# A change to a kernel

A Trainium2 kernel in Tile. Each change is traced through the code before it is run; then its result is given, and at the end why.

## The inputs

From the reference program:

~~~python
D_MODEL = 1024
BATCH = 1
SEQ = 512
DEPTH = 2
N_MIXERS = 4
EPS = 1e-6
Q_BLOCK = 128
D_FF = 4 * D_MODEL
DSA_HEADS = 8
DSA_HEAD_DIM = D_MODEL // DSA_HEADS
IDX_HEADS = 8
IDX_DIM = 64
TOPK_MAX = 256
DSA_IN = 3 * D_MODEL + IDX_HEADS * IDX_DIM + IDX_DIM + IDX_HEADS
CONV_WIDTH = 31
MLA_HEADS = 16
MLA_Q_LORA = 384
MLA_KV_LORA = 256
MLA_NOPE = 64
MLA_ROPE = 32
MLA_V = 64
ROPE_THETA = 10000.0
MLA_IN = MLA_Q_LORA + MLA_KV_LORA + MLA_ROPE
GDN_HEADS = 8
GDN_DK = 128
GDN_DV = 128
GDN_CONV = 4
GDN_CHUNK = 64
GDN_HK = GDN_HEADS * GDN_DK
GDN_HV = GDN_HEADS * GDN_DV
GDN_IN = 2 * GDN_HK + 2 * GDN_HV + 2 * GDN_HEADS
kernel_name = 'hybrid_dsa_conformer_mla_gdn_trunk'
_first_inputs = setup_inputs
_narrow_inputs = setup_inputs
~~~

The reference program's inputs, by name, type and shape:

~~~text
x: float32 [1, 512, 1024]
norm_mix_g: float32 [2, 1024]
norm_mlp_g: float32 [2, 1024]
final_g: float32 [1024]
mlp_w1: float32 [2, 1024, 4096]
mlp_w2: float32 [2, 4096, 1024]
dsa_w_in: float32 [1, 1024, 3656]
dsa_idx_k_g: float32 [1, 64]
dsa_idx_k_b: float32 [1, 64]
dsa_w_out: float32 [1, 1024, 1024]
conv_w_pw1: float32 [1, 1024, 2048]
conv_b_pw1: float32 [1, 2048]
conv_w_dw: float32 [1, 31, 1024]
conv_b_dw: float32 [1, 1024]
conv_ln_g: float32 [1, 1024]
conv_ln_b: float32 [1, 1024]
conv_w_pw2: float32 [1, 1024, 1024]
conv_b_pw2: float32 [1, 1024]
mla_w_in: float32 [0, 1024, 672]
mla_q_norm_g: float32 [0, 384]
mla_w_uq: float32 [0, 384, 1536]
mla_kv_norm_g: float32 [0, 256]
mla_w_ukv: float32 [0, 256, 2048]
mla_w_out: float32 [0, 1024, 1024]
gdn_w_in: float32 [0, 1024, 4112]
gdn_conv_w: float32 [0, 4, 3072]
gdn_a_log: float32 [0, 8]
gdn_dt_bias: float32 [0, 8]
gdn_o_norm_g: float32 [0, 128]
gdn_w_out: float32 [0, 1024, 1024]
~~~

## The kernel

This version passes the check below. Parts that the changes do not touch are left out, as marked.

~~~python
import math
from contextlib import ExitStack
import concourse.bass as bass
import concourse.tile as tile
from concourse import mybir
from concourse.masks import make_identity
from concourse._compat import with_exitstack
F32 = mybir.dt.float32
F32R = mybir.dt.float32r
AF = mybir.ActivationFunctionType
OP = mybir.AluOpType
PSUM = bass.MemoryType.PSUM
P = 128
S = 512
D = 1024
KC = D // P
NB = S // P
DFF = 4096
H = 8
IH = 8
ID = 64
TOPK = 128
TAPS = 31
PAD = TAPS - 1
EPS = 1e-6
# ... lines 26 to 38 stand in the diff
    tc: tile.TileContext,
    x, norm_mix_g, norm_mlp_g, final_g, mlp_w1, mlp_w2,
    dsa_w_in, dsa_idx_k_g, dsa_idx_k_b, dsa_w_out,
    conv_w_pw1, conv_b_pw1, conv_w_dw, conv_b_dw, conv_ln_g, conv_ln_b, conv_w_pw2, conv_b_pw2,
    out,
):
    nc = tc.nc
    const = ctx.enter_context(tc.tile_pool(name="const", bufs=1))
    resid = ctx.enter_context(tc.tile_pool(name="resid", bufs=1))
    wraw = ctx.enter_context(tc.tile_pool(name="wraw", bufs=2))
    tmp = ctx.enter_context(tc.tile_pool(name="tmp", bufs=3))
    acc = ctx.enter_context(tc.tile_pool(name="acc", bufs=4, space=PSUM))
    def rows(w):
        return w.rearrange("(k p) c -> p k c", p=P)
    def load(w, k0, kn, c0, cn):
        t = wraw.tile([P, kn, cn], F32, tag="wraw", name="wraw")
        nc.sync.dma_start(t, rows(w)[:, k0:k0 + kn, c0:c0 + cn])
        return t
    wsplit = []
    def split(src, eng=None, pool=None, tag="w", bufs=None):
        a, b = src.shape[1], src.shape[2]
        hi = (pool or wsplit[-1]).tile([P, a, b], F32R, tag=tag + "hi", name=tag + "hi", bufs=bufs)
        lo = (pool or wsplit[-1]).tile([P, a, b], F32R, tag=tag + "lo", name=tag + "lo", bufs=bufs)
        nc.scalar.activation(hi, src, AF.Copy)
        (eng or nc.vector).tensor_sub(lo, src, hi.bitcast(F32))
        return hi, lo
    def mm3(ps, wh, wl, xh, xl, start, stop):
        nc.tensor.matmul(ps, wh, xh, start=start, stop=False)
        nc.tensor.matmul(ps, wh, xl, start=False, stop=False)
# ... lines 68 to 79 stand in the diff
                        if half not in raws:
                            if len(raws) > 1:
# ... lines 82 to 94 stand in the diff
    ones = const.tile([P, P], F32, name="ones")
# ... lines 96 to 101 stand in the diff
                            pattern=[[-1, P]], channel_multiplier=1)
    mhalf = const.tile([P, 8], F32, name="mhalf")
    nc.gpsimd.memset(mhalf, -0.5)
    pm0 = const.tile([P, 2 * KC], F32, name="pm0")
    pv = const.tile([P, P], F32, name="pv")
    cw = const.tile([P, KC, TAPS], F32, name="cw")
    hT = [resid.tile([P, S], F32, name=f"hT{c}") for c in range(KC)]
    ghi = [resid.tile([P, S], F32R, name=f"ghi{c}") for c in range(KC)]
    glo = [resid.tile([P, S], F32R, name=f"glo{c}") for c in range(KC)]
    g2 = list(zip(ghi, glo))
    vecs = {}
    def vec(name, c=0):
        if name == "mix":
            return pm0[:, c:c + 1]
        return pv[:, vecs[name] + c:vecs[name] + c + 1]
    def scaled(c, g, src=None, cs=slice(0, S)):
        src = hT[c][:, cs] if src is None else src
        nc.scalar.activation(ghi[c][:, cs], src, AF.Copy, scale=g)
        nc.vector.scalar_tensor_tensor(glo[c][:, cs], src, g, ghi[c][:, cs].bitcast(F32),
                                       op0=OP.mult, op1=OP.subtract)
    def inv_root(ps, n, scale, name):
        v = tmp.tile([P, 8], F32, tag="small", name="v")
        nc.vector.tensor_scalar(v[:, :n], ps, scale, EPS, op0=OP.mult, op1=OP.add)
        r = tmp.tile([P, 8], F32, tag=name, name=name, bufs=1)
        nc.gpsimd.tensor_tensor(r[:, :n], v[:, :n], mhalf[:, :n], op=OP.pow)
        return r[:, :n]
    def broadcast(cols, n, ps):
        dg = tmp.tile([P, NB, P], F32, tag="sq", name="diag")
        for b in range(n):
            nc.vector.tensor_scalar(dg[:, b, :], ident, cols[:, b:b + 1], None, op0=OP.mult)
            nc.tensor.matmul(ps[:, b * P:(b + 1) * P], ones, dg[:, b, :], start=True, stop=True)
        t = tmp.tile([P, S], F32, tag="rmsb", name="rmsb", bufs=1)
        nc.scalar.activation(t[:, :n * P], ps[:, :n * P], AF.Copy)
        return t
    def rms_start():
        return [tmp.tile([P, S], F32, tag="ss", name="ss", bufs=1), {}]
    def rms_add(st, c, cs=slice(0, S)):
        sq = tmp.tile([P, S], F32, tag="sq", name="sq")
        nc.scalar.activation(sq[:, cs], hT[c][:, cs], AF.Square)
        ss, seen = st
        if cs.start not in seen:
            seen[cs.start] = sq
        elif seen[cs.start] is not None:
            nc.gpsimd.tensor_add(ss[:, cs], seen[cs.start][:, cs], sq[:, cs])
# ... lines 146 to 153 stand in the diff
    w_in = dsa_w_in[0]
    with tc.tile_pool(name="wsplit_att", bufs=5) as ws, \
            tc.tile_pool(name="att", bufs=1) as att, \
            tc.tile_pool(name="att_ps", bufs=2, space=PSUM) as att_ps:
        wsplit.append(ws)
        def lg():
            return att_ps.tile([P, S], F32, tag="lg", name="lg")
        def misc():
            return att_ps.tile([P, S], F32, tag="misc", name="misc")
        nkw = ID + IH
        ki_h = att.tile([P, S], F32R, name="ki_h")
        ki_l = att.tile([P, S], F32R, name="ki_l")
        wi = att.tile([P, NB, IH], F32, name="wi")
        score = [None] + [att.tile([P, (i + 1) * P], F32, name=f"score{i}") for i in range(1, NB)]
        def ev():
            return att.tile([P, S], F32, tag="ev", name="ev", bufs=3)
        with tc.tile_pool(name="setup", bufs=1) as setup:
            warm = setup.tile([P, 8], F32, name="warm")
            nc.scalar.activation(warm, mhalf, AF.Copy)
            vm = setup.tile([2 * KC, P], F32, name="vm")
# ... lines 174 to 177 left out
            for i in range(4):
                xs.append(setup.tile([P, NB, 2 * P], F32, name=f"xs{i}"))
                nc.sync.dma_start(xs[i], xv[:, :, i * 2 * P:(i + 1) * 2 * P])
                xw.append(setup.tile([P, 2, nx], F32, name=f"xw{i}"))
                nc.scalar.dma_start(xw[i], rows(w_in)[:, 2 * i:2 * i + 2, 3 * D:])
# ... lines 183 to 190 left out
            for name, a in (("mlp", norm_mlp_g), ("bpw1", conv_b_pw1), ("bdw", conv_b_dw), ("lng", conv_ln_g),
                            ("lnb", conv_ln_b), ("bpw2", conv_b_pw2)):
# ... lines 193 to 196 left out
            cwr = setup.tile([TAPS, D], F32, name="cwr")
            nc.sync.dma_start(cwr, conv_w_dw[0])
            pm_ps = misc()
            nc.tensor.transpose(pm_ps[:, :2 * KC], vm, ident[:2 * KC, :2 * KC])
            nc.vector.tensor_copy(pm0, pm_ps[:, :2 * KC])
            k_ps, q_ps = bank(), [bank(), bank()]
            def stream(k):
                hi, lo = split(xw[k // 2][:, k % 2:k % 2 + 1, 2 * P:], nc.gpsimd, setup, "xw", 2)
                hi, lo = hi[:, 0, :], lo[:, 0, :]
                first, last = k == 0, k == KC - 1
                mm3(k_ps[:nkw], hi[:, 2 * P:], lo[:, 2 * P:], ghi[k], glo[k], first, last)
                for j in range(2):
                    js = slice(j * P, (j + 1) * P)
                    mm3(q_ps[j][:, P:], hi[:, js], lo[:, js], ghi[k][:, P:], glo[k][:, P:], first, last)
            for c in range(KC):
                ps = misc()
                for b in range(NB):
                    nc.tensor.transpose(ps[:, b * P:(b + 1) * P],
                                        xs[c // 2][:, b, (c % 2) * P:(c % 2 + 1) * P], ident)
                scaled(c, vec("mix", c), ps)
                if c % 2:
                    nc.scalar.activation(hT[c], ps, AF.Copy)
                else:
                    nc.vector.tensor_copy(hT[c], ps)
# ... lines 221 to 229 left out
            for i in range(4):
                for b in range(NB):
                    sq = tmp.tile([P, S], F32, tag="sq", name="sq")
# ... lines 233 to 252 left out
            for b in range(NB):
                nc.vector.tensor_scalar(kc[:, b, :], kt[:, b, :ID], mu[:, b:b + 1], None, op0=OP.subtract)
            ksq = setup.tile([P, NB, ID], F32, tag="ksq", name="ksq")
            nc.vector.tensor_mul(ksq, kc, kc)
            var = setup.tile([P, NB], F32, tag="var", name="var")
            nc.vector.reduce_sum(var, ksq, axis=mybir.AxisListType.X)
            kr = inv_root(var, NB, 1.0 / ID, "kr")
            kn = ev().rearrange("p (b r d) -> p b r d", b=NB, r=2)
            kn_ps = misc()
            for b in range(NB):
                for r in range(2):
                    nc.vector.tensor_scalar(kn[:, b, r, :], kc[:, b, :], kr[:, b:b + 1], None, op0=OP.mult)
                nc.tensor.transpose(kn_ps[:, b * P:(b + 1) * P], kn[:, b].rearrange("p a d -> p (a d)"), ident)
            kif = ev()
            nc.vector.tensor_scalar(kif, kn_ps, vec("ikg"), vec("ikb"), op0=OP.mult, op1=OP.add)
            nc.scalar.activation(ki_h, kif, AF.Copy)
            nc.vector.tensor_sub(ki_l, kif, ki_h.bitcast(F32))
            def q_rest(j):
                q_ps.append(bank())
                for k2 in range(0, KC, 2):
                    hi, lo = split(xw[k2 // 2][:, :, (j - 2) * P:(j - 1) * P], None, setup, "xv", 2)
                    for z in range(2):
                        k = k2 + z
                        mm3(q_ps[j][:, P:], hi[:, z, :], lo[:, z, :], ghi[k][:, P:], glo[k][:, P:],
                            k == 0, k == KC - 1)
            q_rest(2)
            q_rest(3)
            cps = misc()
            for c in range(KC):
                nc.tensor.transpose(cps[:, c * 32:c * 32 + TAPS], cwr[:, c * P:(c + 1) * P], ident[:TAPS, :TAPS])
            nc.vector.tensor_copy(cw, cps[:, :KC * 32].rearrange("p (c t) -> p c t", t=32)[:, :, :TAPS])
        def evac2(ps, th, tl, cs=slice(0, S), eng=nc.vector):
            f = ev()[:, cs]
            nc.vector.tensor_mul(f, ps[:, cs], rrow[:, cs])
            nc.scalar.activation(th, f, AF.Copy)
            eng.tensor_sub(tl, f, th.bitcast(F32))
        with tc.tile_pool(name="heads", bufs=1) as heads:
            vps, vh, vl, v3, v_raw = [], [], [], [], []
            def v_part(half, ks):
                for k in ks:
                    if k == 0:
                        vps[:] = [bank(f"vps{b}") for b in range(NB)]
                    if k % 4 == 0:
                        v_raw[:] = [load(w_in, k, 4, 2 * D + half * S, S)]
                    hi, lo = split(v_raw[0][:, k % 4:k % 4 + 1, :], nc.gpsimd)
                    for b in range(NB):
                        tb = slice(b * P, (b + 1) * P)
                        mm3(vps[b], ghi[k][:, tb], glo[k][:, tb], hi[:, 0, :], lo[:, 0, :], k == 0, k == KC - 1)
            def v_end():
                vh.clear()
                vl.clear()
                v3.clear()
                for b in range(NB):
                    if b == NB - 1:
                        f = heads.tile([P, S], F32, tag="v3", name="v3")
                        nc.scalar.activation(f, vps[b], AF.Copy, scale=rcol[:, b:b + 1])
                        v3.append(f)
                        continue
                    f = ev()
                    nc.scalar.activation(f, vps[b], AF.Copy, scale=rcol[:, b:b + 1])
                    th = heads.tile([P, S], F32R, tag=f"vh{b}", name="vh")
                    tl = heads.tile([P, S], F32R, tag=f"vl{b}", name="vl")
                    nc.scalar.activation(th, f, AF.Copy)
                    nc.vector.tensor_sub(tl, f, th.bitcast(F32))
                    vh.append(th)
                    vl.append(tl)
            qk = {}
            pr = {"k": proj(w_in[:, D:2 * D], g2, eng=nc.gpsimd), "q": proj(w_in[:, :D], g2, eng=nc.gpsimd)}
            def slot(kind, h, part):
# ... lines 322 to 328 stand in the diff
                for j in range(IH // 2):
                    qh = idx.tile([P, S - P], F32R, tag="qh", name="qh", bufs=4)
                    ql = idx.tile([P, S - P], F32R, tag="ql", name="ql", bufs=4)
                    evac2(q_ps[j], qh, ql, slice(P, S))
                    qi.append((qh, ql))
                def scores(j):
                    qh, ql = qi[j]
                    for i in range(1, NB):
                        n = (i + 1) * P
                        for r in range(2):
                            h = (2 * j + r + IH // 2) % IH
                            rp = slice(r * ID, (r + 1) * ID)
                            q = slice((i - 1) * P, i * P)
                            sp = lg()
                            mm3(sp[:, :n], qh[rp, q], ql[rp, q], ki_h[rp, :n], ki_l[rp, :n], True, True)
                            w = wi[:, i, h:h + 1]
                            if j + r == 0:
                                nc.vector.tensor_scalar(score[i], sp[:, :n], 0.0, w, op0=OP.max, op1=OP.mult)
                            else:
                                rl = idx.tile([P, S], F32, tag="rl", name="rl", bufs=2)
                                nc.scalar.activation(rl[:, :n], sp[:, :n], AF.Relu)
                                nc.vector.scalar_tensor_tensor(score[i], rl[:, :n], w, score[i],
                                                               op0=OP.mult, op1=OP.add)
                def topk(rounds):
                    for _ in rounds:
                        m8s = []
                        for i in range(1, NB):
                            m8s.append(att.tile([P, 8], F32, tag=f"m8{i}", name="m8", bufs=2))
# ... lines 357 to 366 left out
                v_part(0, range(3, KC))
# ... lines 368 to 370 left out
                ahead = [(kind, 2 * z + r) for z in range(2) for kind in "kq" for r in range(2)]
                for r in range(0, TOPK // 8, 2):
                    qk_block(*ahead[r // 2])
                    topk(range(r, r + 2))
                for i in range(1, NB):
                    nc.vector.tensor_scalar(score[i], score[i], CUT, NEG, op0=OP.is_gt, op1=OP.mult)
                bias = [tri] + score[1:]
            with tc.tile_pool(name="att_p", bufs=2) as att_p:
                probs, oT = {}, {}
                def soft(h):
                    kh, kl = qk["k", h]
# ... lines 382 to 385 left out
                    for i in range(NB):
                        n = (i + 1) * P
                        q = slice(i * P, n)
                        lp = lg()
                        nw = max(n, 2 * P)
                        mm3(lp[:, :nw], qh[:, q], ql[:, q], kh[:, :nw], kl[:, :nw], True, True)
                        pt = att_p.tile([P, n], F32, tag=f"p{i}", name="p")
                        nc.vector.tensor_tensor_reduce(pt, lp[:, :n], bias[i], op0=OP.add, op1=OP.min,
                                                       scale=-(P ** -0.5), scalar=3.0e38, accum_out=nm[:, i:i + 1])
                        nc.scalar.activation(pt, pt, AF.Exp, bias=nm[:, i:i + 1], scale=-1.0,
                                             accum_out=sm[:, i:i + 1])
                        pm.append(pt)
# ... lines 398 to 402 left out
                def apply(h):
# ... lines 404 to 406 left out
                    for j in range(NB):
# ... lines 408 to 411 left out
                        if j < NB - 1:
                            th = att_p.tile([P, n], F32R, tag=f"pth{j}", name="pth", bufs=1)
                            tl = att_p.tile([P, n], F32R, tag=f"ptl{j}", name="ptl", bufs=1)
                            nc.scalar.activation(th, tp[:, :n], AF.Copy)
                            nc.vector.tensor_sub(tl, tp[:, :n], th.bitcast(F32))
                            mm3(op[:, j * P:], vh[j][:, hc], vl[j][:, hc], th, tl, j == 0, False)
                        else:
                            tf = att_p.tile([P, n], F32, tag="ptf", name="ptf", bufs=1)
                            nc.scalar.activation(tf, tp[:, :n], AF.Copy)
                            nc.tensor.matmul(op[:, j * P:], v3[0][:, hc], tf, start=False, stop=True)
                    if h < 4:
                        th = heads.tile([P, S], F32R, name=f"oh{h}")
                        tl = heads.tile([P, S], F32R, name=f"ol{h}")
                    else:
                        th, tl = slot("q", h, "h"), slot("q", h, "l")
                    nc.scalar.activation(th, op, AF.Copy)
                    nc.vector.tensor_sub(tl, op, th.bitcast(F32))
                    oT[h] = th, tl
                wo_raw, wo_ps, wo_units = {}, {}, {}
                def wo(j, ks):
                    for k in ks:
                        kh = k // 4
                        if kh not in wo_raw:
                            wo_raw[kh] = load(dsa_w_out[0], kh * 4, 4, 0, S)
                        if j not in wo_ps:
                            wo_ps[j] = bank()
                        if (j, kh) not in wo_units:
                            wo_units[j, kh] = split(wo_raw[kh][:, :, j * P:(j + 1) * P], nc.gpsimd)
                        hi, lo = wo_units[j, kh]
                        mm3(wo_ps[j], hi[:, k % 4, :], lo[:, k % 4, :], *oT[k], k == 0, k == KC - 1)
# ... lines 442 to 459 left out
                v_part(1, range(4, KC))
# ... lines 461 to 468 left out
                soft(7)
                wo(3, range(4))
                apply(6)
                apply(7)
                for j in range(4):
                    wo(j, (4, 5, 6))
                st = rms_start()
                def wo_end(c, ps):
                    nc.vector.tensor_add(hT[c], ps, hT[c])
                    scaled(c, vec("mlp", c))
                    rms_add(st, c)
                for j in range(4):
                    wo(j, (7,))
# ... lines 482 to 516 stand in the diff
            hid = up_proj(mlp_w1[0][:, g * D:(g + 1) * D], rr, mlp, st if g == 0 else None)
            down = proj(mlp_w2[0][g * D:(g + 1) * D, :], hid)
# ... lines 519 to 669 stand in the diff
        nc.scalar.dma_start(fg, final_g.rearrange("(o d) -> o d", o=1).to_broadcast([P, D]))
        y = [m2.tile([P, D], F32, name=f"y{b}") for b in range(NB)]
        ysq = m2.tile([P, NB, 2], F32, name="ysq")
        def residual():
            for b in range(NB):
                for half in range(2):
                    ps = m2_ps.tile([P, S], F32, tag="misc", name="rt")
                    for z in range(4):
                        c = 4 * half + z
                        nc.tensor.transpose(ps[:, z * P:(z + 1) * P], hT[c][:, b * P:(b + 1) * P], ident)
                    nc.scalar.activation(y[b][:, half * S:(half + 1) * S], ps, AF.Copy)
        def squares(b, half):
            sq = tmp.tile([P, S], F32, tag="sq", name="sq")
            nc.scalar.activation(sq, y[b][:, half * S:(half + 1) * S], AF.Square, accum_out=ysq[:, b, half:half + 1])
        def finish(b):
            s1 = m2.tile([P, 1], F32, tag="fs", name="fs", bufs=2)
            nc.vector.tensor_add(s1, ysq[:, b, 0:1], ysq[:, b, 1:2])
            r1 = inv_root(s1, 1, 1.0 / D, f"fr{b}")
            for half in range(2):
                hs = slice(half * S, (half + 1) * S)
                o = m2.tile([P, S], F32, tag="hr", name="fo", bufs=2)
                nc.vector.scalar_tensor_tensor(o, y[b][:, hs], r1, fg[:, hs], op0=OP.mult, op1=OP.mult)
# ... lines 692 to 698 stand in the diff
            for half in range(2):
                hs = slice(half * S, (half + 1) * S)
                last = g == NG - 1 and half == 1
                dps = [bank(f"dps{b}") for b in range(NB)]
                def mms(b, k, u):
                    tb = slice(b * P, (b + 1) * P)
                    mm3(dps[b], hid[k][0][:, tb], hid[k][1][:, tb], u[0][:, 0, :], u[1][:, 0, :],
                        k == 0, k == KC - 1)
                for k0 in (0, 4):
                    raw = load(w2, k0, 4, half * S, S)
                    units = []
                    for z in range(4):
                        u = split(raw[:, z:z + 1, :])
                        units.append(u)
                        if not (last and k0):
                            for b in range(NB):
                                mms(b, k0 + z, u)
                for b in range(NB):
                    if last:
# ... lines 718 to 720 left out
                    if g == NG - 1:
                        squares(b, half)
                    if last:
                        finish(b)
_INS = ['x', 'norm_mix_g', 'norm_mlp_g', 'final_g', 'mlp_w1', 'mlp_w2',
        'dsa_w_in', 'dsa_idx_k_g', 'dsa_idx_k_b', 'dsa_w_out',
        'conv_w_pw1', 'conv_b_pw1', 'conv_w_dw', 'conv_b_dw', 'conv_ln_g', 'conv_ln_b', 'conv_w_pw2', 'conv_b_pw2']
def kernel(**inputs):
# ... lines 729 to 733 left out
    for name in _INS:
        a = _np.ascontiguousarray(inputs[name])
        arrays[f"in_{name}_dram"] = a
        args.append(nc.dram_tensor(f"in_{name}_dram", a.shape, mybir.dt.from_np(a.dtype), kind="ExternalInput").ap())
    args.append(nc.dram_tensor("out_0_dram", (1, S, D), F32, kind="ExternalOutput").ap())
# ... lines 739 to 742 left out
~~~

## The check

Each version is built for the chip and then run in the instruction-level simulator with its race detector on. The run must end, and the outputs must be finite and agree with the reference within bounds. A version can fail by a data race, a semaphore race, a deadlock, NaN or inf, wrong values, a read of memory that it has not written, or a refusal by the build. The simulator fills memory that was never written with NaN and refuses most reads of bytes that still belong to an earlier tile. Tile gives a tile its slot at its first write; tiles of one tag take their slots in the order in which the code first writes them, while other ready work may be reordered; a deadlock over slots is found when the kernel is built.

## Change 1, to the kernel above

~~~diff
--- before.py
+++ after.py
@@ -26,13 +26,20 @@
 NEG = -3.0e38
 TAKEN = -3.3e38
 CUT = -3.2e38
-PE_TAPS = (7, 7, 7, 7, 7, 7, 7, 7)
-POOL_TAPS = (11, 11, 11, 11, 11, 11, 11, 9)
-DIAGS = 14
-UNITS = 13
+TAPS0 = ((0, 14), (0, 14), (2, 13), (2, 13), (9, 12), (9, 12), (9, 12), (13, 9))
+TAPS1 = ((12, 8), (12, 8), (12, 8), (12, 8), (12, 8), (12, 8), (12, 8), (12, 8))
+DIAGS = 3
+UNITS = 14
 PROD = 3
-LATE = 2
-MEAN_LAG = 3
+FULL = 4
+EARLY = 4
+PER = 2
+HID = 10
+PILOT = 2
+KEEP = 4
+CHAINS = 2
+DG = 4
+AHEAD = 1
 @with_exitstack
 def kernel_body(
     ctx: ExitStack,
@@ -68,12 +75,13 @@
         nc.tensor.matmul(ps, wl, xh, start=False, stop=stop)
     def bank(name="mm"):
         return acc.tile([P, S], F32, tag="mm", name=name)
-    def proj(w, x2, order=(0, 1), eng=None):
+    def proj(w, x2, eng=None):
         raws = {}
-        def block(js, cs=slice(0, S), kept=None):
+        def block(js, cs=slice(0, S), kept=None, pss=None, ks=range(KC), first=True, last=True):
             kept = {} if kept is None else kept
-            pss = [bank() for _ in js]
-            for kh in order:
+            pss = pss or [bank() for _ in js]
+            for n, k in enumerate(ks):
+                kh = k // 4
                 for j in js:
                     half, r = divmod(j, 2)
                     if (j, kh) not in kept:
@@ -82,13 +90,12 @@
                                 raws.pop(next(iter(raws)))
                             raws[half] = load(w, 0, KC, half * 2 * P, 2 * P)
                         kept[j, kh] = split(raws[half][:, kh * 4:kh * 4 + 4, r * P:(r + 1) * P], eng)
-                for z in range(4):
-                    xh, xl = x2[kh * 4 + z]
-                    for j, ps in zip(js, pss):
-                        hi, lo = kept[j, kh]
-                        mm3(ps[:, cs], hi[:, z, :], lo[:, z, :], xh[:, cs], xl[:, cs],
-                            kh == order[0] and z == 0, kh == order[1] and z == 3)
-            return pss if len(pss) > 1 else pss[0]
+                xh, xl = x2[k]
+                for j, ps in zip(js, pss):
+                    hi, lo = kept[j, kh]
+                    mm3(ps[:, cs], hi[:, k % 4, :], lo[:, k % 4, :], xh[:, cs], xl[:, cs],
+                        first and n == 0, last and n == len(ks) - 1)
+            return pss
         return block
     ident = const.tile([P, P], F32, name="ident")
     make_identity(nc, ident)
@@ -96,6 +103,8 @@
     nc.gpsimd.memset(ones, 1.0)
     ones_d = const.tile([P, P], F32, name="ones_d")
     nc.gpsimd.memset(ones_d, 1.0 / D)
+    ones_p = const.tile([P, P], F32, name="ones_p")
+    nc.gpsimd.memset(ones_p, 1.0 / (PILOT * P))
     tri = const.tile([P, P], F32, name="tri")
     nc.gpsimd.memset(tri, 0.0)
     nc.gpsimd.affine_select(out=tri, in_=tri, compare_op=OP.is_ge, fill=NEG, base=0,
@@ -146,8 +155,8 @@
             seen[cs.start] = None
         else:
             nc.gpsimd.tensor_add(ss[:, cs], ss[:, cs], sq[:, cs])
-    def rms_cols(st):
-        ps = bank("rms_ps")
+    def rms_cols(st, ps=None):
+        ps = ps or bank("rms_ps")
         for b in range(NB):
             nc.tensor.matmul(ps[:, b:b + 1], st[0][:, b * P:(b + 1) * P], ones[:, 0:1], start=True, stop=True)
         return inv_root(ps[:, :NB], NB, 1.0 / D, "rms")
@@ -322,7 +331,7 @@
                 return heads.tile([P, S], F32R, tag=f"{kind}{h % 4}{part}", name=f"{kind}{part}")
             def qk_block(kind, h):
                 th, tl = slot(kind, h, "h"), slot(kind, h, "l")
-                evac2(pr[kind]([h]), th, tl, eng=nc.gpsimd)
+                evac2(pr[kind]([h])[0], th, tl, eng=nc.gpsimd)
                 qk[kind, h] = th, tl
             with tc.tile_pool(name="idx", bufs=2) as idx:
                 qi = []
@@ -482,35 +491,42 @@
                     wo_end(j, wo_ps[j])
                 oproj = proj(dsa_w_out[0], [oT[h] for h in range(H)])
                 for c in range(4, KC):
-                    wo_end(c, oproj([c]))
-    def up_proj(w, rr, pool, st=None, order=(0, 1)):
-        block = proj(w, g2, order)
+                    wo_end(c, oproj([c])[0])
+    def up_proj(w, rr, pool, st=None, block=None, ahead=()):
+        block = block or proj(w, g2)
         hid = []
         def hidden(ps):
             r = pool.tile([P, S], F32, tag="hr", name="hr", bufs=2)
             nc.vector.scalar_tensor_tensor(r, ps, 0.0, rr[0], op0=OP.max, op1=OP.mult)
             f = pool.tile([P, S], F32, tag="hf", name="hf", bufs=2)
             nc.scalar.activation(f, r, AF.Square)
-            th = pool.tile([P, S], F32R, tag="hh", name="hh", bufs=12)
-            tl = pool.tile([P, S], F32R, tag="hl", name="hl", bufs=12)
+            th = pool.tile([P, S], F32R, tag="hh", name="hh", bufs=HID)
+            tl = pool.tile([P, S], F32R, tag="hl", name="hl", bufs=HID)
             nc.scalar.activation(th, r, AF.Square)
             nc.vector.tensor_sub(tl, f, th.bitcast(F32))
             hid.append((th, tl))
-        ahead = 0
+        done = 0
         if st is not None:
-            first = [block([0])]
+            first = list(ahead) or block([0])
             cols = rms_cols(st)
-            first.append(block([1]))
+            first += block([1]) if len(first) < 2 else []
             rr[:] = [broadcast(cols, NB, bank("bc"))]
             for ps in first:
                 hidden(ps)
-            ahead = 2
-        for j in range(ahead, KC):
-            hidden(block([j]))
+            done = 2
+        for j in range(done, KC):
+            hidden(block([j])[0])
         return hid
     NG = DFF // D
-    ws_ctx = ExitStack()
-    wsplit.append(ws_ctx.enter_context(tc.tile_pool(name="wsplit_mid", bufs=UNITS)))
+    aproj = proj(conv_w_pw1[0][:, :D], g2)
+    gproj = proj(conv_w_pw1[0][:, D:], g2)
+    pw1, pw1_kept = [], ({}, {})
+    def pw1_first(k):
+        for i, p in enumerate((aproj, gproj)):
+            ps = p([0], kept=pw1_kept[i], pss=pw1[i:i + 1], ks=(k,), first=k == 0, last=k == KC - 1)
+            if k == 0:
+                pw1.extend(ps)
+    wsplit.append(ctx.enter_context(tc.tile_pool(name="wsplit_mid", bufs=UNITS)))
     with tc.tile_pool(name="mlp", bufs=1) as mlp:
         rr = []
         for g in range(NG):
@@ -519,151 +535,167 @@
             if g == NG - 1:
                 st = rms_start()
             for c in range(KC):
-                ps = down([c])
+                ps = down([c])[0]
                 nc.vector.tensor_add(hT[c], ps, hT[c])
                 if g == NG - 1:
                     scaled(c, vec("mix", KC + c))
                     rms_add(st, c)
+                    if c >= AHEAD:
+                        pw1_first(c - AHEAD)
+            if g == NG - 1:
+                for k in range(KC - AHEAD, KC):
+                    pw1_first(k)
     HS = S // 2
     halves = [slice(0, HS), slice(HS, S)]
     with tc.tile_pool(name="cv", bufs=1) as cv, \
             tc.tile_pool(name="cv_ps", bufs=2, space=PSUM) as cv_ps:
-        vs = [cv.tile([P, S], F32, name=f"v{c}") for c in range(KC)]
-        mean_e = cv.tile([P, S], F32, name="mean_e")
+        us = [cv.tile([P, PAD + S], F32, name=f"u{c}") for c in range(KC)]
+        for u in us:
+            nc.gpsimd.memset(u[:, :PAD], 0.0)
+        vs = [u[:, :S] for u in us]
         rr = []
         with tc.tile_pool(name="cv_t", bufs=2) as cv_t:
-            cwh = cv.tile([P, KC, TAPS], F32R, name="cwh")
-            cwl = cv.tile([P, KC, TAPS], F32, name="cwl")
-            nc.vector.tensor_copy(cwh, cw)
-            nc.vector.tensor_sub(cwl, cw, cwh.bitcast(F32))
-            cwhf = cwh.bitcast(F32)
-            aproj = proj(conv_w_pw1[0][:, :D], g2)
-            gproj = proj(conv_w_pw1[0][:, D:], g2)
-            def gated(c, aps, gps, cs=slice(0, S), g=None):
-                us = slice(0 if cs.start == 0 else PAD + cs.start, PAD + cs.stop)
-                if g is None:
-                    u = cv_t.tile([P, PAD + S], F32, tag="u", name="u", bufs=3)
-                    uh = cv_t.tile([P, PAD + S], F32R, tag="uh", name="uh")
-                    ul = cv_t.tile([P, PAD + S], F32R, tag="ul", name="ul")
-                    nc.gpsimd.memset(u[:, :PAD], 0.0)
-                    dg = []
-                    for t in range(PE_TAPS[c]):
-                        dh = cv_t.tile([P, P], F32R, tag="dh", name="dh", bufs=DIAGS)
-                        dl = cv_t.tile([P, P], F32R, tag="dl", name="dl", bufs=DIAGS)
-                        nc.scalar.activation(dh, ident, AF.Copy, scale=cwhf[:, c, t:t + 1])
-                        nc.scalar.activation(dl, ident, AF.Copy, scale=cwl[:, c, t:t + 1])
-                        dg.append((dh, dl))
-                    cps = cv_ps.tile([P, S], F32, tag="conv", name="conv", bufs=3)
-                    pa = cv_t.tile([P, S], F32, tag="pa", name="pa")
-                    g = u, uh, ul, dg, cps, pa
-                u, uh, ul, *_ = g
+            def cbank():
+                return cv_ps.tile([P, S], F32, tag="conv", name="pw2")
+            def gated(c, aps, gps):
                 tg = cv_t.tile([P, S], F32, tag="tg", name="tg")
-                nc.vector.tensor_mul(tg[:, cs], gps[:, cs], rr[0][:, cs])
-                nc.scalar.activation(tg[:, cs], tg[:, cs], AF.Sigmoid, bias=vec("bpw1", KC + c))
-                ta = cv_t.tile([P, S], F32, tag="ta", name="ta")
-                nc.vector.tensor_mul(ta[:, cs], aps[:, cs], rr[0][:, cs])
-                nc.vector.scalar_tensor_tensor(u[:, PAD + cs.start:PAD + cs.stop], ta[:, cs], vec("bpw1", c), tg[:, cs],
-                                               op0=OP.add, op1=OP.mult)
-                nc.scalar.activation(uh[:, us], u[:, us], AF.Copy)
-                nc.vector.tensor_sub(ul[:, us], u[:, us], uh[:, us].bitcast(F32))
-                return g
-            def taps(c, g, cs):
-                u, uh, ul, dg, cps, pa = g
-                def sh(a, t):
-                    return a[:, cs.start + t:cs.stop + t]
-                for t, (dh, dl) in enumerate(dg):
-                    mm3(cps[:, cs], dh, dl, sh(uh, t), sh(ul, t), t == 0, t == len(dg) - 1)
-                p0, d0 = PE_TAPS[c], PE_TAPS[c] + POOL_TAPS[c]
-                nc.scalar.activation(pa[:, cs], sh(u, p0), AF.Identity, bias=vec("bdw", c), scale=cw[:, c, p0:p0 + 1])
-                for t in range(p0 + 1, d0):
-                    pt = cv_t.tile([P, S], F32, tag="pt", name="pt", bufs=PROD)
-                    nc.scalar.activation(pt[:, cs], sh(u, t), AF.Copy, scale=cw[:, c, t:t + 1])
-                    nc.gpsimd.tensor_add(pa[:, cs], pa[:, cs], pt[:, cs])
-                for t in range(d0, TAPS):
-                    nc.vector.scalar_tensor_tensor(cps[:, cs], sh(u, t), cw[:, c, t:t + 1], cps[:, cs],
-                                                   op0=OP.mult, op1=OP.add)
-                nc.vector.tensor_add(vs[c][:, cs], cps[:, cs], pa[:, cs])
-            def mean_part(cc, cs):
-                ps = cv_ps.tile([P, S], F32, tag="mean", name="mean", bufs=1)
-                for c in cc:
-                    nc.tensor.matmul(ps[:, cs], ones_d, vs[c][:, cs], start=(c == cc[0]), stop=(c == cc[-1]))
-                    yield ps
+                nc.vector.tensor_mul(tg, gps, rr[0])
+                nc.scalar.activation(tg, tg, AF.Sigmoid, bias=vec("bpw1", KC + c))
+                ta = cv_t.tile([P, S], F32, tag="ta", name="ta", bufs=1)
+                nc.vector.tensor_mul(ta, aps, rr[0])
+                nc.vector.scalar_tensor_tensor(us[c][:, PAD:], ta, vec("bpw1", c), tg, op0=OP.add, op1=OP.mult)
+            pilot = cv.tile([P, S], F32, name="pilot")
+            def taps(c, cs, npe, npool):
+                u, v = us[c], vs[c][:, cs]
+                n = cs.stop - cs.start
+                d0 = npe + npool
+                def sh(t):
+                    return u[:, cs.start + t:cs.stop + t]
+                def wt(t):
+                    return cw[:, c, t:t + 1]
+                if npe:
+                    cps = cv_ps.tile([P, S], F32, tag="conv", name="conv")[:, :n]
+                    for t0 in range(0, npe, DG):
+                        m = min(DG, npe - t0)
+                        dg = cv_t.tile([P, DG, P], F32, tag="dg", name="dg", bufs=DIAGS)
+                        nc.vector.tensor_mul(dg[:, :m], ident.unsqueeze(1).to_broadcast([P, m, P]),
+                                             cw[:, c, t0:t0 + m].unsqueeze(2).to_broadcast([P, m, P]))
+                        for t in range(t0, t0 + m):
+                            nc.tensor.matmul(cps, dg[:, t - t0, :], sh(t), start=t == 0, stop=t == npe - 1)
+                pa = cv_t.tile([P, S], F32, tag="pa", name="pa", bufs=CHAINS)[:, :n]
+                nc.scalar.activation(pa, sh(npe), AF.Identity, bias=vec("bdw", c), scale=wt(npe))
+                for t in range(npe + 1, d0):
+                    pt = cv_t.tile([P, S], F32, tag="pt", name="pt", bufs=PROD)[:, :n]
+                    nc.scalar.activation(pt, sh(t), AF.Copy, scale=wt(t))
+                    nc.gpsimd.tensor_add(pa, pa, pt)
+                va = cv_t.tile([P, S], F32, tag="va", name="va", bufs=CHAINS)[:, :n]
+                if c < PILOT:
+                    nc.vector.tensor_scalar(va, sh(d0), wt(d0), None, op0=OP.mult)
+                else:
+                    nc.vector.scalar_tensor_tensor(va, sh(d0), wt(d0), pilot[:, cs], op0=OP.mult, op1=OP.subtract)
+                for t in range(d0 + 1, TAPS):
+                    nc.vector.scalar_tensor_tensor(va, sh(t), wt(t), va, op0=OP.mult, op1=OP.add)
+                if npe:
+                    nc.vector.tensor_add(va, va, cps)
+                nc.vector.tensor_add(v, va, pa)
+            cols_ps = cv_ps.tile([P, S], F32, name="cols", bufs=1)[:, :2 * NB * KC]
+            cols_ps = cols_ps.rearrange("p (i b c) -> p i b c", i=2, b=NB)
+            pilot_ps = cv_ps.tile([P, S], F32, name="pilot_ps", bufs=1)
+            def stat(c, cs):
+                if c < PILOT:
+                    nc.tensor.matmul(pilot_ps, ones_p, vs[c], start=c == 0, stop=c == PILOT - 1)
+                    if c < PILOT - 1:
+                        return
+                    nc.scalar.activation(pilot, pilot_ps, AF.Copy)
+                    for z in range(PILOT):
+                        nc.vector.tensor_sub(vs[z], vs[z], pilot)
+                for z in range(PILOT) if c < PILOT else (c,):
+                    sq = tmp.tile([P, S], F32, tag="sq", name="sq")
+                    nc.scalar.activation(sq[:, cs], vs[z][:, cs], AF.Square)
+                    for i, t in ((0, vs[z]), (1, sq))[z < PILOT:]:
+                        for b in range(cs.start // P, cs.stop // P):
+                            nc.tensor.matmul(cols_ps[:, i, b, z:z + 1], t[:, b * P:(b + 1) * P], ones_d[:, 0:1],
+                                             start=True, stop=True)
             def norm(cs):
-                nb = (cs.stop - cs.start) // P
-                for ps in mean_part(range(KC - LATE, KC), cs):
-                    pass
-                mean = cv_t.tile([P, S], F32, tag="ta", name="mean_t")
-                nc.vector.tensor_add(mean[:, cs], ps[:, cs], mean_e[:, cs])
-                var_ps = bank("var")
+                b0, nb = cs.start // P, HS // P
+                st = cv_t.tile([P, 2, nb], F32, tag="st", name="st")
+                nc.vector.reduce_sum(st[:, 0], cols_ps[:, 0, b0:b0 + nb, PILOT:], axis=mybir.AxisListType.X)
+                nc.vector.reduce_sum(st[:, 1], cols_ps[:, 1, b0:b0 + nb, :], axis=mybir.AxisListType.X)
+                d2 = cv_t.tile([P, nb], F32, tag="d2", name="d2")
+                nc.vector.tensor_mul(d2, st[:, 0], st[:, 0])
+                nc.vector.tensor_sub(d2, st[:, 1], d2)
+                lr = inv_root(d2, nb, 1.0, "lr")
+                ps = bank("lnb")
+                dg = tmp.tile([P, NB, P], F32, tag="sq", name="diag")
+                for i, t in enumerate((st[:, 0], lr)):
+                    for b in range(nb):
+                        nc.vector.tensor_scalar(dg[:, i * nb + b, :], ident, t[:, b:b + 1], None, op0=OP.mult)
+                        nc.tensor.matmul(ps[:, (i * nb + b) * P:(i * nb + b + 1) * P], ones, dg[:, i * nb + b, :],
+                                         start=True, stop=True)
+                dr = cv_t.tile([P, S], F32, tag="ta", name="dr", bufs=1)
+                nc.scalar.activation(dr, ps, AF.Copy)
                 for c in range(KC):
-                    nc.vector.tensor_sub(vs[c][:, cs], vs[c][:, cs], mean[:, cs])
-                    sq = tmp.tile([P, S], F32, tag="sq", name="sq")
-                    nc.scalar.activation(sq[:, cs], vs[c][:, cs], AF.Square)
-                    nc.tensor.matmul(var_ps[:, cs], ones_d, sq[:, cs], start=(c == 0), stop=(c == KC - 1))
-                vr1 = cv.tile([P, S], F32, tag="vr1", name="vr1")
-                nc.scalar.activation(vr1[0:1, cs], var_ps[0:1, cs], AF.Copy)
-                ps = bank("vt")
-                for b in range(nb):
-                    nc.tensor.matmul(ps[:, b:b + 1], vr1[0:1, cs.start + b * P:cs.start + (b + 1) * P],
-                                     ones[0:1, 0:1], start=True, stop=True)
-                lr = broadcast(inv_root(ps[:, :nb], nb, 1.0, "lr"), nb, bank("bc"))
-                for c in range(KC):
-                    nc.vector.tensor_mul(vs[c][:, cs], vs[c][:, cs], lr[:, :nb * P])
-                    nc.scalar.activation(vs[c][:, cs], vs[c][:, cs], AF.Silu, bias=vec("lnb", c), scale=vec("lng", c))
-                    nc.scalar.activation(ghi[c][:, cs], vs[c][:, cs], AF.Copy)
-                    nc.vector.tensor_sub(glo[c][:, cs], vs[c][:, cs], ghi[c][:, cs].bitcast(F32))
-            before, held = None, []
-            means = mean_part(range(KC - LATE), slice(0, S))
+                    v = vs[c][:, cs]
+                    nc.vector.tensor_sub(v, v, dr[:, :HS])
+                    nc.vector.tensor_mul(v, v, dr[:, HS:])
+                    nc.scalar.activation(v, v, AF.Silu, bias=vec("lnb", c), scale=vec("lng", c))
+                    nc.scalar.activation(ghi[c][:, cs], v, AF.Copy)
+                    nc.vector.tensor_sub(glo[c][:, cs], v, ghi[c][:, cs].bitcast(F32))
+            def first(c):
+                cs = slice(0, S) if c < FULL else halves[0]
+                taps(c, cs, *TAPS0[c])
+                stat(c, cs)
             for c in range(KC):
-                late = c >= KC - LATE
-                cs = halves[0] if late else slice(0, S)
-                ka, kg = ({}, {}) if late else (None, None)
-                aps = aproj([c], cs, ka)
                 if c == 0:
-                    cols = rms_cols(st)
-                gps = gproj([c], cs, kg)
-                if c == 0:
-                    rr.append(broadcast(cols, NB, bank("bc")))
-                g = gated(c, aps, gps, cs)
-                if before is not None:
-                    taps(*before)
-                if c > MEAN_LAG:
-                    mp = next(means)
-                before = c, g, cs
-                if late:
-                    held.append((c, g, ka, kg))
-            taps(*before)
-            for mp in means:
-                pass
-            nc.scalar.activation(mean_e, mp, AF.Copy)
+                    rr.append(broadcast(rms_cols(st, cbank()), NB, cbank()))
+                aps, gps = pw1 if c == 0 else (aproj([c])[0], gproj([c])[0])
+                gated(c, aps, gps)
+                if c:
+                    first(c - 1)
+            first(KC - 1)
+            def second(c):
+                taps(c, halves[1], *TAPS1[c])
+                stat(c, halves[1])
+            for c in range(FULL, EARLY):
+                second(c)
             norm(halves[0])
-            cs = halves[1]
-            for c, g, ka, kg in held:
-                gated(c, aproj([c], cs, ka), gproj([c], cs, kg), cs, g)
-                taps(c, g, cs)
             st = rms_start()
             pw2 = proj(conv_w_pw2[0], g2)
             def pw2_end(j, ps, cs):
-                nc.vector.scalar_tensor_tensor(hT[j][:, cs], ps[:, cs], vec("bpw2", j), hT[j][:, cs],
+                nc.vector.scalar_tensor_tensor(hT[j][:, cs], ps, vec("bpw2", j), hT[j][:, cs],
                                                op0=OP.add, op1=OP.add)
                 rms_add(st, j, cs)
+            def pw2_run(js, cs, kept, banks=(bank, bank, bank, bank)):
+                pss = pw2(js, cs, kept, [f() for f in banks[:len(js)]])
+                for j, ps in zip(js, pss):
+                    pw2_end(j, ps[:, cs], cs)
             kept = {}
-            for js in ((0, 1, 2, 3), (4,), (5,), (6,), (7,)):
-                pss = pw2(js, halves[0], kept)
-                for j, ps in zip(js, pss if len(js) > 1 else [pss]):
-                    pw2_end(j, ps, halves[0])
-                if js[0] == 0:
-                    norm(halves[1])
-            for kh in range(2):
-                kept.pop((0, kh))
-            for js in ((1, 2, 3, 4), (5,), (6,), (7,), (0,)):
-                pss = pw2(js, halves[1], kept)
-                for j, ps in zip(js, pss if len(js) > 1 else [pss]):
-                    pw2_end(j, ps, halves[1])
-    ws_ctx.close()
-    wsplit.append(ctx.enter_context(tc.tile_pool(name="wsplit_last", bufs=5)))
-    for c in range(KC):
-        scaled(c, vec("mlp", KC + c))
+            pw2_run((0, 1, 2, 3), halves[0], kept)
+            c = EARLY
+            for j in range(4, KC):
+                while c < KC and c < EARLY + (j - 3) * PER:
+                    second(c)
+                    c += 1
+                if j <= KEEP:
+                    kept.clear()
+                pw2_run((j,), halves[0], kept)
+            for c in range(c, KC):
+                second(c)
+            for c in range(KC):
+                scaled(c, vec("mlp", KC + c), cs=halves[0])
+            up = proj(mlp_w1[1][:, :D], g2)
+            ukept, ahead = {}, []
+            for j in range(2):
+                ahead += up([j], halves[0], ukept, [bank()])
+            norm(halves[1])
+            pw2_run((4, 5, 6, 7), halves[1], kept, (bank, cbank, bank, cbank))
+            kept.clear()
+            pw2_run((0, 1), halves[1], kept)
+            pw2_run((2, 3), halves[1], kept, (cbank, cbank))
+            for c in (4, 5, 6, 7, 0, 1, 2, 3):
+                scaled(c, vec("mlp", KC + c), cs=halves[1])
+            for j in range(2):
+                up([j], halves[1], ukept, ahead[j:j + 1], (4, 5, 6, 7, 0, 1, 2, 3))
     with tc.tile_pool(name="m2", bufs=1) as m2, \
             tc.tile_pool(name="m2_ps", bufs=2, space=PSUM) as m2_ps:
         fg = m2.tile([P, D], F32, name="fg")
@@ -692,7 +724,7 @@
                 (nc.scalar if half else nc.sync).dma_start(out[0, b * P:(b + 1) * P, hs], o)
         rr = []
         for g in range(NG):
-            hid = up_proj(mlp_w1[1][:, g * D:(g + 1) * D], rr, m2, st if g == 0 else None)
+            hid = up_proj(mlp_w1[1][:, g * D:(g + 1) * D], rr, m2, *((st, up, ahead) if g == 0 else ()))
             if g == 0:
                 residual()
             w2 = mlp_w2[1][g * D:(g + 1) * D, :]
~~~

### Trace

1. Hunks in order.
- Constants: `UNITS` 14, `HID` 10, `AHEAD` 1, `PILOT` 2, `FULL` = `EARLY` = `KEEP` = 4, tap tables.
- `proj`: `block` loops over `ks`, accepts `pss`, `first`, `last`, returns a list; tags `wraw`, `whi`, `wlo`, `mm`.
- `ones_p`: 512 B in `const`.
- `rms_cols`: takes an optional bank.
- `qk_block`, `oproj`, `down`: `[0]` on the list.
- `up_proj`: accepts `block`, `ahead`; `hh`/`hl` get 10 slots.
- `aproj`, `gproj`, `pw1_first`: block 0 of pw1 runs inside the last `down` loop.
- `wsplit_mid` stays open to the end; `wsplit_last` is gone.
- Conv stage: `vs` aliases `us`; `cv_ps` holds `conv`, `cols`, `pilot_ps`; new `taps`, `stat`, `norm`, `pw2_run`; `up` runs two blocks ahead.
- Last `up_proj` receives `(st, up, ahead)`.

2. `block` flags. With defaults, `n == 0` starts and `n == 7` stops. In `pw1_first`, `ks=(k,)` gives start at k = 0 and stop at k = 7. At k = 0, `pw1[0:1]` and then `pw1[1:2]` are empty, so each projection draws its own bank, and later trips reuse them. `pw1_first(k)` reads `g2[k]`, written by `scaled(k, ...)` one trip earlier. The accumulation is well formed.

3. `mm` banks in the last MLP group. `acc` has `bufs=4`. `pw1` holds two from c = 1 until `gated(0, ...)`. `down([c])` cycles through the other two, each freed by `tensor_add(hT[c], ps, hT[c])`. `rms_cols(st, cbank())` and `broadcast(..., cbank())` use `conv` banks, so they do not wait on `pw1`.

4. `wraw` slots in the same loop. The pool is `tc.tile_pool(name="wraw", bufs=2)` and `load` always uses `tag="wraw"`. Each `proj` caches `raws[half] = load(w, 0, KC, half * 2 * P, 2 * P)`. That tile is read by the splits of j = 2·half and 2·half+1, for kh = 0 and 1. By hand, for g = 3:
- c = 0: `down` loads D0 and splits (0,0), (0,1).
- c = 1: `down` splits (1,0), (1,1), after which D0 has no reader. `pw1_first(0)` loads A0 (`aproj`) and G0 (`gproj`) and splits only kh = 0 of each. Both slots are now taken.
- c = 2: `divmod(2, 2)` gives half 1, so `down` loads D1, the next `wraw` tile in write order.
Can D1 get a slot? A0 or G0 must be released first.

5. Remaining readers of A0 and G0. The split (0,1) is traced in `pw1_first(4)`, at c = 5. The splits (1,0), (1,1) are traced in `aproj([1])` and `gproj([1])` in the conv stage, where half 0 is still in `raws`, so no reload happens and the same tile is read. The line `raws.pop(next(iter(raws)))` runs only when another half is loaded with `len(raws) > 1`. It drops a Python reference and removes no reader.

6. Can those splits run early and free a slot? Their data input is already loaded. Their outputs, however, are `whi`/`wlo` tiles of `wsplit[-1]`, which is `wsplit_mid` for `down`, `aproj` and `gproj` alike. Tiles of one tag are first written in code order. The order is D(1,1), A(0,0), G(0,0), D(2,0), D(2,1), …, A(0,1), G(0,1). So A(0,1) follows D(2,0). The cycle is:
- D(2,0) reads D1.
- D1 waits for the release of A0 or G0.
- Either release waits for its (0,1) split.
- That split follows D(2,0) in the `whi` order.
The 14 `UNITS` do not help, since the shortage is in `wraw`. In the old code `aproj` and `gproj` first loaded after `down` had finished, so two slots sufficed. Here three tiles are needed at once, on every schedule.

7. PSUM in the conv stage: `acc` 4, `conv` 2, `cols` 1, `pilot_ps` 1, which is the 8 banks that the Trainium skill, "PSUM — Partial Sum Buffer", gives per partition. While `ahead` holds two `mm` banks, `lnb` is freed by the copy to `dr`, and `(bank, cbank, bank, cbank)` draws only two more.

8. `ahead` banks are written at columns 0:256 and later at 256:512, each with start. The same page says a first matmul clears the bank's bits, not its data. The first half has finished accumulating by then, so it survives. Every `cols_ps` matmul is `start=True, stop=True`.

9. Aliasing of `vs` and `us`. Half 0 writes `u[:, 0:256]`. `second(c)` reads `u[:, 256+t:512+t]`, columns 256 to 541, which half 0 leaves alone. `tensor_add(v, va, pa)` is traced after all tap reads, and Tile orders that write. The largest `d0` is 13 + 9 = 22, below 31.

10. Statistics. `cols_ps[:, 0, b, 0:2]` is never written, and the reduce reads `PILOT:` only. Chunks 0 and 1 sum to zero after `pilot` is subtracted, so the mean is complete. Blocks 2 and 3 come from `first` for c < 4 and from `second` for c = 4..7 (j = 4 runs 4 and 5, j = 5 runs 6 and 7), all before `norm(halves[1])`. `pilot` is written in `stat(1)`, before `taps(2)` reads it.

11. `g2` and later slots. `norm(halves[0])` overwrites `ghi` after the last `gated`. Each `scaled(..., cs=...)` follows the last `pw2_run` of its half. Live `whi` tiles peak at 8 kept plus 4 `ukept`, 12 of 14. `pw2_run((0,1,2,3))` needs two raw tiles, which fits. `hid` keeps 8 of 10 slots.

12. SBUF in the last stage, from the printed tiles: `const` 4160, `resid` 49152, `wraw` 16384, `tmp` 10560, `wsplit_mid` 57344, `m2` 69728, total 207328 B. The Trainium skill, "SBUF — State Buffer", gives about 208 KiB usable, which leaves about 5500 B. The attention stage grows by 512 B; some of its tiles are left out, so its total cannot be formed.

13. Operands. GpSimd touches only SBUF tiles. New vector instructions take at most one PSUM input. The tap matmuls are F32 by F32 with at most 512 columns.

14. Weighing. The one fault found is the slot cycle of steps 4 to 6 between `wraw` and `whi`, at `down([2])` of the last group of the first MLP. It is certain on every schedule and is met when the kernel is built, before any value is computed. The other places close on printed lines. The forecast is a deadlock.

Verdict before the run: it deadlocks (chance of passing: 4 in 100).

### Result

The version deadlocked.

~~~text
DeadlockException: Deadlock detected!
Tile wraw_5102 (needed by I-5103, InstDMACopy from kernel.py::62) is waiting for a slot of tag 'wraw' (without tag= or offset=, a tile's tag is its name) of pool 'wraw' (bufs=2); all of that tag's slots are held by wraw_5082, wraw_5092.
If the tiles on a line above must be live at the same time, raise bufs= for their tag or give some of them another tag.
  line 771, in kernel: with tile.TileContext(nc, schedule_with_timeline_sim=True) as tc:
~~~

## Trying a fix

Steps 4 to 6 found it: `wraw_5102`, awaited by `I-5103`, is D1; `wraw_5082` and `wraw_5092` are A0 and G0. Pw1 needs its own two raw slots. A third general slot would overfill the last stage: 8192 B against about 5500 B free.

~~~diff
--- before.py
+++ after.py
@@ -58,6 +58,6 @@
     def rows(w):
         return w.rearrange("(k p) c -> p k c", p=P)
-    def load(w, k0, kn, c0, cn):
-        t = wraw.tile([P, kn, cn], F32, tag="wraw", name="wraw")
+    def load(w, k0, kn, c0, cn, pool=None):
+        t = (pool or wraw).tile([P, kn, cn], F32, tag="wraw", name="wraw")
         nc.sync.dma_start(t, rows(w)[:, k0:k0 + kn, c0:c0 + cn])
         return t
@@ -76,5 +76,5 @@
     def bank(name="mm"):
         return acc.tile([P, S], F32, tag="mm", name=name)
-    def proj(w, x2, eng=None):
+    def proj(w, x2, eng=None, raw_pool=None):
         raws = {}
         def block(js, cs=slice(0, S), kept=None, pss=None, ks=range(KC), first=True, last=True):
@@ -89,5 +89,5 @@
                             if len(raws) > 1:
                                 raws.pop(next(iter(raws)))
-                            raws[half] = load(w, 0, KC, half * 2 * P, 2 * P)
+                            raws[half] = load(w, 0, KC, half * 2 * P, 2 * P, raw_pool)
                         kept[j, kh] = split(raws[half][:, kh * 4:kh * 4 + 4, r * P:(r + 1) * P], eng)
                 xh, xl = x2[k]
@@ -519,6 +519,9 @@
         return hid
     NG = DFF // D
-    aproj = proj(conv_w_pw1[0][:, :D], g2)
-    gproj = proj(conv_w_pw1[0][:, D:], g2)
+    wsplit.append(ctx.enter_context(tc.tile_pool(name="wsplit_mid", bufs=UNITS)))
+    pw1_ctx = ExitStack()
+    pw1_raw = pw1_ctx.enter_context(tc.tile_pool(name="pw1_raw", bufs=2))
+    aproj = proj(conv_w_pw1[0][:, :D], g2, raw_pool=pw1_raw)
+    gproj = proj(conv_w_pw1[0][:, D:], g2, raw_pool=pw1_raw)
     pw1, pw1_kept = [], ({}, {})
     def pw1_first(k):
@@ -527,5 +530,4 @@
             if k == 0:
                 pw1.extend(ps)
-    wsplit.append(ctx.enter_context(tc.tile_pool(name="wsplit_mid", bufs=UNITS)))
     with tc.tile_pool(name="mlp", bufs=1) as mlp:
         rr = []
@@ -697,4 +699,5 @@
             for j in range(2):
                 up([j], halves[1], ukept, ahead[j:j + 1], (4, 5, 6, 7, 0, 1, 2, 3))
+    pw1_ctx.close()
     with tc.tile_pool(name="m2", bufs=1) as m2, \
             tc.tile_pool(name="m2_ps", bufs=2, space=PSUM) as m2_ps:
~~~

D1 now waits only for earlier `down` tiles, and A1 and G1 only for the block 1 splits, traced before them. The pool adds 16384 B: about 203136 B in the MLP stage and 200192 B in the convolution stage, below about 208 KiB. It closes before `m2`, in stack order, so the last stage keeps its total. The remaining risk is a fault in the rewritten convolution stage that the deadlock hid. A pass is likely. Chance of passing: 80 in 100.

The patched version passed the check.

The run passes, not on a chip, so the slot cycle and anything it could have hidden from the check are settled for the check only. The patch cures the fault for the check and keeps the early pw1 block, giving up 16384 B of SBUF in two stages. In the forecast, "only for earlier `down` tiles" is false, since `up_proj` tiles share `wraw`; "only for the block 1 splits" is too, since block 0 splits read A0 and G0.

## Why change 1 failed

The deciding rule is the check's: tiles of one tag are first written in code order, so a split that would release a raw tile cannot overtake an earlier `whi` write that itself waits for that raw slot.

The same shared `load` stood in the earlier kernel. There `aproj` and `gproj` first loaded after `down` had ended, so their raw tiles never competed with its next one.

On a chip. The build stops while the instructions are being ordered, so no program exists and nothing reaches a chip.

The trace in hindsight. Steps 4 to 6 decided it, and the message bears out the tag and that two tiles hold both of its slots.

Step 12 recounts to 207328 B, leaving about 5500 B, but covers printed tiles only, as do the two totals of the fix; left-out lines could add more. In step 14, "The other places close on printed lines" is false, since step 12 left the total of the attention stage open. The patched version leaves that stage's tiles as they were. It also runs the tap, statistics and `pw2_run` lines of steps 7 to 11 unchanged, and the check found no second fault in them.

To carry over. When work is started early inside another loop and both load through one tag, list the last reader of each cached tile and count the tiles live at each new load against `bufs`. Then check whether those last readers wait for the work that needs the new load, for example for its data or because they write a shared tag after it in code order.
